# A change to a kernel

A Trainium2 kernel in Tile for eight cores. Each change is traced through the code before it is run; then its result is given, and at the end why.

## The inputs

From the reference program:

~~~python
D_MODEL = 1024
BATCH = 1
SEQ = 1024
DEPTH = 1
POOL_WINDOWS = (2, 4, 8, 16)
POOL_GROUPS = len(POOL_WINDOWS)
POOL_GROUP_DIM = D_MODEL // 8
POOL_WIDTH = POOL_GROUPS * POOL_GROUP_DIM
DN_HEAD_DIM = 128
DN_HEADS = D_MODEL // 128
DN_WIDTH = DN_HEADS * DN_HEAD_DIM
CONV_WIDTH = 4
CHUNK = 64
FFN_HIDDEN = ((8 * D_MODEL // 3) + 127) // 128 * 128
N_SUBLAYERS = 3
RMS_EPS = 1e-6
L2_EPS = 1e-6
MIX_IN_SIZES = (POOL_WIDTH, DN_WIDTH, DN_WIDTH, DN_WIDTH, DN_WIDTH, DN_HEADS, DN_HEADS, D_MODEL, D_MODEL)
MIX_IN_WIDTH = int(sum(MIX_IN_SIZES))
MIX_IN_SPLITS = tuple(int(s) for s in np.cumsum(MIX_IN_SIZES)[:-1])
kernel_name = "hybrid_pool_deltanet_macaron_adaln"
_drawn_inputs = setup_float32
def setup_float32(seed: int = 0) -> dict:
    key = jax.random.key(0)
    ks = jax.random.split(key, 20)
    D, L, F = D_MODEL, DEPTH, FFN_HIDDEN
    def nrm(k, shape, fan_in):
        return jax.random.normal(k, shape, jnp.float32) * fan_in ** -0.5
    x = jax.random.normal(ks[0], (BATCH, SEQ, D), jnp.float32)
    c = jax.random.normal(ks[1], (BATCH, D), jnp.float32)
    ada_w = 0.5 * nrm(ks[2], (L, D, N_SUBLAYERS * 3 * D), D)
    ada_b = 0.01 * jax.random.normal(ks[3], (L, N_SUBLAYERS * 3 * D), jnp.float32)
    norm_g = 1.0 + 0.05 * jax.random.normal(ks[4], (L, N_SUBLAYERS, D), jnp.float32)
    ffn1_w_in = nrm(ks[5], (L, D, 2 * F), D)
    ffn1_w_out = nrm(ks[6], (L, F, D), F)
    ffn2_w_in = nrm(ks[7], (L, D, 2 * F), D)
    ffn2_w_out = nrm(ks[8], (L, F, D), F)
    mix_w_in = nrm(ks[9], (L, D, MIX_IN_WIDTH), D)
    conv_w = nrm(ks[10], (L, CONV_WIDTH, 3 * DN_WIDTH), CONV_WIDTH)
    a_log = jnp.log(jax.random.uniform(ks[11], (L, DN_HEADS), jnp.float32, minval=1.0, maxval=16.0))
    dt = jnp.exp(jax.random.uniform(ks[12], (L, DN_HEADS), jnp.float32,
                                    minval=math.log(1e-3), maxval=math.log(1e-1)))
    dt_bias = dt + jnp.log(-jnp.expm1(-dt))
    dn_norm_g = 1.0 + 0.05 * jax.random.normal(ks[13], (L, DN_HEAD_DIM), jnp.float32)
    pool_w = nrm(ks[14], (L, POOL_GROUPS, POOL_GROUP_DIM, POOL_GROUP_DIM), POOL_GROUP_DIM)
    pool_scale = 1.0 + 0.1 * jax.random.normal(ks[15], (L, POOL_WIDTH), jnp.float32)
    pool_proj = nrm(ks[16], (L, POOL_WIDTH, D), POOL_WIDTH)
    dn_proj = nrm(ks[17], (L, DN_WIDTH, D), DN_WIDTH)
    mix_w_out = nrm(ks[18], (L, D, D), D)
    final_g = 1.0 + 0.05 * jax.random.normal(ks[19], (D,), jnp.float32)
    return {"x": x, "c": c, "ada_w": ada_w, "ada_b": ada_b, "norm_g": norm_g,
            "ffn1_w_in": ffn1_w_in, "ffn1_w_out": ffn1_w_out,
            "ffn2_w_in": ffn2_w_in, "ffn2_w_out": ffn2_w_out,
            "mix_w_in": mix_w_in, "conv_w": conv_w, "a_log": a_log, "dt_bias": dt_bias,
            "dn_norm_g": dn_norm_g, "pool_w": pool_w, "pool_scale": pool_scale,
            "pool_proj": pool_proj, "dn_proj": dn_proj, "mix_w_out": mix_w_out,
            "final_g": final_g}
def setup_float32(seed=0):
    import zlib
    import numpy as np
    out = dict(_drawn_inputs(seed))
    spreads = {}
    factors = {'ada_b': 6.341, 'norm_g': 3.496, 'dn_norm_g': 8.0, 'pool_scale': 3.628}
    for name, (base, spread) in spreads.items():
        noise = np.random.default_rng([zlib.crc32(name.encode()), seed]).standard_normal(out[name].shape)
        drawn = base * np.exp(spread * noise) if base else spread * noise
        out[name] = __import__('jax').numpy.asarray(drawn.astype(out[name].dtype))
    for name, factor in factors.items():
        out[name] = (out[name] * factor).astype(out[name].dtype)
    return out
def setup_inputs():
    return {k: jnp.asarray(v).astype(jnp.bfloat16) for k, v in setup_float32(0).items()}
~~~

## The kernel

This version passes the check below. Parts that the changes do not touch are left out, as marked.

~~~python
import numpy as np
import ml_dtypes
from concourse import mybir
import concourse.bass as bass
AF = mybir.ActivationFunctionType
ALU = mybir.AluOpType
BF = mybir.dt.bfloat16
F32 = mybir.dt.float32
AX = mybir.AxisListType
G8 = [list(range(8))]
ALLC = ("core_a", "core_b", "hbm")
T = 1024
D = 1024
TB = 256
NB = T // TB
NT = TB // 128
HS = 352
MT = [(0, 128), (128, 128), (256, 96)]
# ... lines 19 to 31 left out
def _const_bf():
    p = np.arange(128)
    ident = np.eye(128, dtype=np.float32)
    cols = [ident]
    j = p[:, None]
    i = p[None, :]
    for l in range(7):
        m = ((j >> (l + 1)) == (i >> (l + 1))) & (((j >> l) & 1) == 0) & (((i >> l) & 1) == 1)
        cols.append(m.astype(np.float32))
    return np.concatenate(cols, axis=1).astype(ml_dtypes.bfloat16)
def _const_f32():
    p = np.arange(128)
    ident = np.eye(128, dtype=np.float32)
    upper = (p[:, None] <= p[None, :]).astype(np.float32)
    neg = np.where(p[:, None] <= p[None, :], 0.0, -1e30).astype(np.float32)
    return np.concatenate([ident, upper, neg], axis=1)
def _core_table():
    rows = []
    for r in range(8):
# ... lines 51 to 54 left out
        rows.append(onehot + cont + [1.0 / w] + corr + [0.0] * 4)
    return np.array(rows, dtype=np.float32)
def kernel(tc, ins, outs):
    nc = tc.nc
    out = outs[0]
    mm = nc.tensor.matmul
    from contextlib import ExitStack
    with ExitStack() as es:
        P1 = es.enter_context(tc.tile_pool(name="const", bufs=1))
        PB = es.enter_context(tc.tile_pool(name="blk", bufs=1))
# ... lines 65 to 72 stand in the diff
            return PS.tile([128, 512], F32, name="sml")
        def smlb():
            return PS.tile([128, 1024], BF, name="smlb", tag="sml")
        cbf_d = nc.inline_tensor(_const_bf(), name="cbf_d")
        cf_d = nc.inline_tensor(_const_f32(), name="cf_d")
        ct_d = nc.inline_tensor(_core_table(), name="ct_d")
# ... lines 79 to 146 stand in the diff
        onesf = P1.tile([128, 128], F32, name="onesf")
        onesb = P1.tile([128, 128], BF, name="onesb")
        nc.gpsimd.memset(onesf[:], 1.0)
        nc.gpsimd.memset(onesb[:], 1.0)
        nhalf = P1.tile([128, 8], F32, name="nhalf")
        nc.gpsimd.memset(nhalf[:], -0.5)
        def rsq(dst, src):
            nc.gpsimd.tensor_tensor(dst, src, nhalf[:, 0:src.shape[-1]], ALU.pow)
        strm = [None]
        def exchange(dst, src, kind, pat, st=None):
            with tc.collective(replica_groups=G8, shared_outs=[dst], sems=1, stream=strm[0]) as cc:
# ... lines 158 to 179 stand in the diff
        nc.vector.tensor_copy(rowsT[:], prw[:, 0:96])
        mod = P1.tile([128, 72], F32, name="mod")
        gA = P1.tile([128, 3, 8], F32, name="gA")
        def ada_fin(ar, lo, hi):
            nc.vector.tensor_reduce(mod[:, lo:hi], ar[:].rearrange("p r c -> p c r"), AX.X, ALU.add)
# ... lines 185 to 191 stand in the diff
            return mod[:, s * 24 + k:s * 24 + k + 1]
        ss0 = P1.tile([128, 8], F32, name="ss0")
        rs0 = P1.tile([128, 8], F32, name="rs0")
        h1 = P1.tile([128, 8, T], BF, name="h1")
        xoT = P1.tile([128, T], BF, name="xoT")
        for t in range(8):
            junk = P0.tile([128, 1024], BF, name="junk")
            if t % 2 == 0:
                nc.scalar.activation(junk[:], xn[:, t, :], AF.Square, accum_out=ss0[:, t:t + 1])
            else:
                nc.vector.tensor_tensor_reduce(junk[:], xn[:, t, :], xn[:, t, :], 1.0, 0.0, ALU.mult, ALU.add, ss0[:, t:t + 1])
        for t4 in range(NB):
            tsl = slice(t4 * NT, (t4 + 1) * NT)
            nc.gpsimd.tensor_scalar(rs0[:, tsl], ss0[:, tsl], 1.0 / D, EPS, ALU.mult, ALU.add)
            rsq(rs0[:, tsl], rs0[:, tsl])
            for t in range(t4 * NT, (t4 + 1) * NT):
                nc.vector.tensor_scalar(xn[:, t, :], xn[:, t, :], rs0[:, t:t + 1], None, ALU.mult)
            for k in range(8):
                pt = smlb()
                for tt in range(NT):
                    t = t4 * NT + tt
                    nc.tensor.transpose(pt[:, tt * 128:(tt + 1) * 128], xn[:, t, k * 128:(k + 1) * 128], ident)
                dst = h1[:, k, t4 * TB:(t4 + 1) * TB]
                if k % 2 == 0:
                    nc.vector.tensor_scalar(dst, pt[:, 0:TB], gA[:, 0, k:k + 1], sh(0, k), ALU.mult, ALU.add)
                else:
                    nc.scalar.activation(dst, pt[:, 0:TB], AF.Identity, bias=sh(0, k), scale=gA[:, 0, k:k + 1])
        pxo = smlb()
# ... lines 220 to 238 stand in the diff
        nc.vector.tensor_copy(r2T[:, 0:17], pr2[:, 0:17])
        cdiag = P1.tile([128, 12, 128], BF, name="cdiag")
        for j in range(12):
            nc.vector.tensor_scalar(cdiag[:, j, :], ident, r2T[:, j:j + 1], None, ALU.mult)
        dng = r2T[:, 12:13]
        for g in range(4):
            nc.vector.tensor_scalar(ppj[:, g, :], ppj[:, g, :], r2T[:, 13 + g:14 + g], None, ALU.mult)
        pwT = P0.tile([128, 4, 128], BF, name="pwT")
        ppw = smlb()
        for g in range(4):
            nc.tensor.transpose(ppw[:, g * 128:(g + 1) * 128], plw[:, g, :], ident)
        nc.vector.tensor_copy(pwT[:].rearrange("p g n -> p (g n)"), ppw[:, 0:512])
        wcomb = P1.tile([64, 8, 128], BF, name="wcomb")
        for g2 in range(2):
            pwc = sml()
            for q in range(4):
                r = g2 * 4 + q
                mm(pwc[0:64, q * 128:(q + 1) * 128], lhsT=pwT[:, r // 2, (r % 2) * 64:(r % 2) * 64 + 64], rhs=ppj[:, r // 2, :], start=True, stop=True)
            nc.vector.tensor_copy(wcomb[:, g2 * 4:g2 * 4 + 4, :].rearrange("p g n -> p (g n)"), pwc[0:64, :])
        nalog = P1.tile([128, 1], F32, name="nalog")
        dtb = P1.tile([128, 1], F32, name="dtb")
# ... lines 260 to 272 stand in the diff
            evc[0] += 1
            if evc[0] % 2:
# ... lines 275 to 320 stand in the diff
            nc.vector.tensor_reduce(st[:], xa[:, :, TB:MW].bitcast(F32).rearrange("p r t -> p t r"), AX.X, ALU.add)
            nc.gpsimd.tensor_scalar(st[:], st[:], 1.0 / D, EPS, ALU.mult, ALU.add)
            rsq(st[:], st[:])
            pb = rowbcast(st)
# ... lines 325 to 333 stand in the diff
            def proj(lhs, rows_):
                p = big()
# ... lines 336 to 348 stand in the diff
                for j in range(4):
                    o = t0 + 1 + j
                    mm(p[:, 0:TB], lhsT=cdiag[:, q * 4 + j, :], rhs=qkvr[:, q, o:o + TB], start=(j == 0), stop=(j == 3))
                c_ = PW.tile([128, TB], BF, name="cv%d" % q)
                nc.scalar.activation(c_[:], p[:, 0:TB], AF.Silu)
                cv.append(c_)
# ... lines 355 to 361 stand in the diff
            nc.scalar.activation(sc[:, BETA, :], pbv[:, 0, :], AF.Tanh, scale=0.5)
# ... lines 363 to 377 stand in the diff
            rlast = PW.tile([128, NT], F32, name="rlast")
            nc.vector.tensor_copy(rlast[:], pR[:, 0:TB].rearrange("p (t c) -> p t c", c=128)[:, :, 127])
            nc.vector.tensor_sub(sc[:, EKD, :], rlast[:], sc[:, NGC, :])
            dT = PW.tile([128, TB], F32, name="dT")
            for tt in range(NT):
                nc.vector.scalar_tensor_tensor(dT[:, tt * 128:(tt + 1) * 128], pR[:, tt * 128:(tt + 1) * 128], sc[:, NGC, tt:tt + 1], negm, ALU.subtract, ALU.min)
            DT = PW.tile([128, TB], BF, name="DT")
            eR = PW.tile([128, TB], BF, name="eR")
            eL = PW.tile([128, NT], F32, name="eL")
            nc.scalar.activation(DT[:], dT[:], AF.Exp)
            nc.scalar.activation(eR[:], pR[:, 0:TB], AF.Exp)
            nc.scalar.activation(eL[:], rlast[:], AF.Exp)
            nc.scalar.activation(sc[:, EG, :], sc[:, NGC, :], AF.Exp)
            nc.scalar.activation(sc[:, EKD, :], sc[:, EKD, :], AF.Exp)
            pn = sml()
            for w_, src in ((0, ks), (1, qs)):
                s2 = PW.tile([128, TB], BF, name="s2")
                nc.vector.tensor_tensor(s2[:], src[:], src[:], ALU.mult)
                for tt in range(NT):
                    mm(pn[:, w_ * NT + tt:w_ * NT + tt + 1], lhsT=s2[:, tt * 128:(tt + 1) * 128], rhs=onesb[:, 0:1], start=True, stop=True)
            n2 = PW.tile([128, 2, NT], F32, name="n2")
            nc.vector.tensor_scalar(n2[:].rearrange("p a b -> p (a b)"), pn[:, 0:2 * NT], EPS, None, ALU.add)
            rsq(sc[:, RK, :], n2[:, 0, :])
            rsq(sc[:, RQ, :], n2[:, 1, :])
            nc.vector.tensor_mul(sc[:, BR, :], sc[:, BETA, :], sc[:, RK, :])
            nc.vector.tensor_mul(sc[:, BRR, :], sc[:, BR, :], sc[:, RK, :])
            nc.vector.tensor_mul(sc[:, IRK, :], n2[:, 0, :], sc[:, RK, :])
            nc.vector.tensor_scalar(sc[:, NEK, :], sc[:, EG, :], -1.0, None, ALU.mult)
            nc.vector.tensor_mul(sc[:, KD, :], sc[:, EKD, :], sc[:, RK, :])
# ... lines 407 to 410 left out
            for tt in range(NT):
                nc.tensor.transpose(pv[:, tt * 128:(tt + 1) * 128], vs[:, tt * 128:(tt + 1) * 128], ident)
# ... lines 413 to 415 left out
            for tt in range(NT):
                sl = slice(tt * 128, (tt + 1) * 128)
                nc.scalar.activation(neK[:, tt, :], pk[:, sl], AF.Copy, scale=sc[:, NEK, tt:tt + 1])
                nc.vector.tensor_scalar(kdN[:, tt, :], pk[:, sl], sc[:, KD, tt:tt + 1], None, ALU.mult)
                nc.vector.tensor_scalar(vN[:, tt, :], pv[:, sl], sc[:, IRK, tt:tt + 1], None, ALU.mult)
            qd = PW.tile([128, TB], BF, name="qd")
            nc.vector.tensor_tensor(qd[:], qs[:], eR[:], ALU.mult)
            pKK = sml()
            for tt in range(NT):
                sl = slice(tt * 128, (tt + 1) * 128)
                mm(pKK[:, sl], lhsT=ks[:, sl], rhs=ks[:, sl], start=True, stop=True)
            pKQ = sml()
            for tt in range(NT):
                sl = slice(tt * 128, (tt + 1) * 128)
                mm(pKQ[:, sl], lhsT=ks[:, sl], rhs=qs[:, sl], start=True, stop=True)
            Bm = PW.tile([128, NT, 128], BF, name="Bm")
            KQ = PW.tile([128, NT, 128], BF, name="KQ")
            for tt in range(NT):
                sl = slice(tt * 128, (tt + 1) * 128)
                nc.vector.scalar_tensor_tensor(Bm[:, tt, :], pKK[:, sl], sc[:, BRR, tt:tt + 1], DT[:, sl], ALU.mult, ALU.mult)
                nc.vector.scalar_tensor_tensor(KQ[:, tt, :], pKQ[:, sl], sc[:, RK, tt:tt + 1], DT[:, sl], ALU.mult, ALU.mult)
            def maskd(l, eng):
                ml = PW.tile([128, NT, 128], BF, name="ml")
# ... lines 439 to 471 stand in the diff
            WT = PW.tile([128, NT, 128], BF, name="WT")
            evac(WT[:].rearrange("p a b -> p (a b)"), pW[:, 0:TB])
            pO = big()
            Scur = S_state[0]
            for tt in range(NT):
                sl = slice(tt * 128, (tt + 1) * 128)
                pv_ = sml()
                mm(pv_[:, 0:128], lhsT=Y[:, tt, :], rhs=vN[:, tt, :], start=True, stop=False)
                mm(pv_[:, 0:128], lhsT=WT[:, tt, :], rhs=Scur[:], start=False, stop=True)
                vn = PW.tile([128, 128], BF, name="vn")
                nc.vector.tensor_scalar(vn[:], pv_[:, 0:128], sc[:, BR, tt:tt + 1], None, ALU.mult)
                pS = sml()
                mm(pS[:, 0:128], lhsT=kdN[:, tt, :], rhs=vn[:], start=True, stop=True)
                mm(pO[:, sl], lhsT=Scur[:], rhs=qd[:, sl], start=True, stop=False)
                mm(pO[:, sl], lhsT=vn[:], rhs=KQ[:, tt, :], start=False, stop=True)
                Sn = PW.tile([128, 128], BF, name="Sn")
                nc.vector.scalar_tensor_tensor(Sn[:], Scur[:], eL[:, tt:tt + 1], pS[:, 0:128], ALU.mult, ALU.add)
# ... lines 489 to 491 left out
            nc.scalar.activation(so[:], pO[:, 0:TB], AF.Square)
            pm = sml()
            for tt in range(NT):
                mm(pm[:, tt:tt + 1], lhsT=so[:, tt * 128:(tt + 1) * 128], rhs=onesb[:, 0:1], start=True, stop=True)
            fo = PW.tile([128, NT], F32, name="fo")
            nc.vector.tensor_scalar(sc[:, QSC, :], sc[:, RQ, :], 128.0 ** -0.5, None, ALU.mult)
            nc.vector.tensor_mul(sc[:, TMP, :], sc[:, QSC, :], sc[:, QSC, :])
            nc.vector.tensor_mul(fo[:], sc[:, TMP, :], pm[:, 0:NT])
# ... lines 500 to 508 stand in the diff
            ogm = PW.tile([128, TB], BF, name="ogm")
# ... lines 510 to 516 stand in the diff
            nc.vector.scalar_tensor_tensor(pb_[:, 3:xw], pa[:, 1:xw - 2], ctab[0:64, 8:9], pa[:, 3:xw], ALU.mult, ALU.add)
            nc.vector.scalar_tensor_tensor(pa[:, 7:xw], pb_[:, 3:xw - 4], ctab[0:64, 9:10], pb_[:, 7:xw], ALU.mult, ALU.add)
            nc.vector.scalar_tensor_tensor(pb_[:, 15:xw], pa[:, 7:xw - 8], ctab[0:64, 10:11], pa[:, 15:xw], ALU.mult, ALU.add)
            if b == 0:
                nc.vector.tensor_mul(pb_[:, 16:32], pb_[:, 16:32], ctab[0:64, 12:28])
            pld = PW.tile([64, TB], BF, name="pld")
            nc.vector.scalar_tensor_tensor(pld[:], pb_[:, 16:xw], ctab[0:64, 11:12], base[:, 16:xw], ALU.mult, ALU.subtract)
            pall = PL.tile([64, 8, TB], BF, name="pall")
# ... lines 525 to 533 stand in the diff
                mm(ya[:, 0:TB], lhsT=wcomb[:, r, :], rhs=pall[:, r, :], start=(r == 0), stop=(r == 7))
            m1 = PW.tile([128, TB], BF, name="m1")
            nc.vector.scalar_tensor_tensor(m1[:], tgs[0][:], 1.0, ya[:, 0:TB], ALU.add, ALU.mult)
            exchange(oall[:], ogm[:], "repeat", "R p f -> S p R f")
            yb = big()
            for r in range(8):
                mm(yb[:, 0:TB], lhsT=dnp[:, r, :], rhs=oall[:, r, :], start=(r == 0), stop=(r == 7))
            m2 = PW.tile([128, TB], BF, name="m2")
            nc.vector.scalar_tensor_tensor(m2[:], tgs[1][:], 1.0, yb[:, 0:TB], ALU.add, ALU.mult)
            mg = PW.tile([128, TB], BF, name="mg")
            nc.vector.tensor_add(mg[:], m1[:], m2[:])
            mall = PL.tile([128, 8, TB], BF, name="mall")
            exchange(mall[:], mg[:], "repeat", "R p f -> S p R f")
            px2 = big()
            for r in range(8):
                mm(px2[:, 0:TB], lhsT=mxo[:, r, :], rhs=mall[:, r, :], start=(r == 0), stop=(r == 7))
            x2 = PW.tile([128, MW], BF, name="x2")
# ... lines 551 to 574 stand in the diff
                for r in range(8):
# ... lines 576 to 587 stand in the diff
            nc.gpsimd.tensor_scalar(st[:], st[:], 1.0 / D, EPS, ALU.mult, ALU.add)
# ... lines 589 to 593 stand in the diff
~~~

## The check

Each version is built for the chip and then run in the instruction-level simulator with its race detector on. The run must end, and the outputs must be finite and agree with the reference within bounds. A version can fail by a data race, a semaphore race, a deadlock, NaN or inf, wrong values, a read of memory that it has not written, or a refusal by the build. The simulator fills memory that was never written with NaN and refuses most reads of bytes that still belong to an earlier tile. Tile gives a tile its slot at its first write; tiles of one tag take their slots in the order in which the code first writes them, while other ready work may be reordered; a deadlock over slots is found when the kernel is built.

## Change 1, to the kernel above

~~~diff
--- before.py
+++ after.py
@@ -65,8 +65,11 @@
         PW = es.enter_context(tc.tile_pool(name="work", bufs=2))
         es0 = ExitStack()
         P0 = es0.enter_context(tc.tile_pool(name="start", bufs=1))
-        PP = es.enter_context(tc.tile_pool(name="pbig", bufs=5, space=bass.MemoryType.PSUM))
+        PF = es.enter_context(tc.tile_pool(name="pffn", bufs=3, space=bass.MemoryType.PSUM))
+        PP = es.enter_context(tc.tile_pool(name="pmix", bufs=2, space=bass.MemoryType.PSUM))
         PS = es.enter_context(tc.tile_pool(name="psml", bufs=3, space=bass.MemoryType.PSUM))
+        def ffb():
+            return PF.tile([128, 2, 256], F32, name="ffb")
         def big():
             return PP.tile([128, 512], F32, name="big")
         def sml():
@@ -79,68 +82,82 @@
         pid = nc.sync.partition_id()
         rows = P0.tile([128, 128], BF, name="rows")
         rows2 = P0.tile([32, 128], BF, name="rows2")
-        cbf = P1.tile([128, 8 * 128], BF, name="cbf")
+        c1 = P0.tile([1, 128], BF, name="c1")
+        idt = P1.tile([128, 128], BF, name="idt")
+        cbf = P1.tile([128, 7 * 128], BF, name="cbf")
         cf = P1.tile([128, 3 * 128], F32, name="cf")
         ctab = P1.tile([128, 32], F32, name="ctab")
-        adaw = P0.tile([128, 9216], BF, name="adaw")
+        adaw = [P0.tile([128, n], BF, name="adaw%d" % i) for i, n in enumerate((2048, 4096, 3072))]
         xn = P0.tile([128, 8, 1024], BF, name="xn")
         xo = P0.tile([128, 8, 128], BF, name="xo")
         w1i = P1.tile([128, 8, 2, HS], BF, name="w1i")
         w1o = P1.tile([128, 3, 1024], BF, name="w1o")
         w2i = P1.tile([128, 8, 2, HS], BF, name="w2i")
         w2o = P1.tile([128, 3, 1024], BF, name="w2o")
-        wm = P1.tile([128, 8, 6, 128], BF, name="wm")
-        wx = P1.tile([128, 8, 66], BF, name="wx")
+        wm = P1.tile([128, 8, 834], BF, name="wm")
         dnp = P1.tile([128, 8, 128], BF, name="dnp")
         mxo = P1.tile([128, 8, 128], BF, name="mxo")
         ppj = P0.tile([128, 4, 128], BF, name="ppj")
         plw = P0.tile([128, 4, 128], BF, name="plw")
-        fgb = P1.tile([128, 1024], BF, name="fgb")
+        fgo = P1.tile([128, 128], BF, name="fgo")
         hsc = P0.tile([128, 2], BF, name="hsc")
+        SYNC = mybir.DependencyInfo(mybir.DependencyClass.Sync, mybir.DependencyReason.DATA)
+        hist = []
         sq_ = nc.sync.dma_start
         aq_ = nc.scalar.dma_start
-        aq_(out=cbf[:], in_=cbf_d[:, :])
-        aq_(out=adaw[:, 0:2048], in_=ins["ada_w"][0][:, 0:2048])
+        def ld(out, in_, **kw):
+            d = nc.sync.dma_start(out=out, in_=in_, **kw)
+            if len(hist) >= 3:
+                tc.add_manual_dep(d.ins, hist[-3].ins.name, SYNC, reason="paced load")
+            hist.append(d)
+        aq_(out=c1[:], in_=ins["c"][:, :])
+        aq_(out=adaw[0][:], in_=ins["ada_w"][0][:, 0:2048])
         aq_(out=rows[0:72, :], in_=ins["ada_b"][0].rearrange("(a b) -> a b", b=128))
         aq_(out=rows[72:96, :], in_=ins["norm_g"][0].rearrange("s (a b) -> (s a) b", b=128))
-        for t in range(8):
+        sq_(out=idt[:], in_=cbf_d[:, 0:128])
+        for t in range(4):
             sq_(out=xn[:, t, :], in_=ins["x"][0, t * 128:(t + 1) * 128, :])
-        sq_(out=ctab[:], in_=ct_d[bass.ds(pid, 1), :].partition_broadcast(128))
-        wv = ins["ffn1_w_in"][0].rearrange("(k p) n -> p k n", p=128)
-        w1src = [wv[:, :, bass.ds(pid * HS, HS)], wv[:, :, bass.ds(pid * HS + 2816, HS)]]
-        sq_(out=w1i[:, :, 0, :], in_=w1src[0])
-        sq_(out=w1i[:, :, 1, :], in_=w1src[1])
-        aq_(out=cf[:], in_=cf_d[:, :])
-        sq_(out=xo[:], in_=ins["x"][0].rearrange("(t p) n -> p t n", p=128)[:, :, bass.ds(pid * 128, 128)])
-        def load_wo(dst, src):
-            aq_(out=dst[:, 0:2, :], in_=src[0:256, :].rearrange("(m p) n -> p m n", p=128))
-            aq_(out=dst[0:96, 2, :], in_=src[256:352, :])
-        load_wo(w1o, ins["ffn1_w_out"][0])
-        aq_(out=adaw[:, 2048:9216], in_=ins["ada_w"][0][:, 2048:9216])
-        for pt in range(3):
-            sq_(out=rows2[pt * 4:pt * 4 + 4, :], in_=ins["conv_w"][0][:, bass.ds(pid * 128 + pt * 1024, 128)])
-        sq_(out=rows2[12:13, :], in_=ins["dn_norm_g"][:, :])
-        sq_(out=rows2[13:17, :], in_=ins["pool_scale"][0].rearrange("(a b) -> a b", b=128))
-        sq_(out=hsc[:, 0:1], in_=ins["a_log"][0:1, 0:1].partition_broadcast(128))
-        sq_(out=hsc[:, 1:2], in_=ins["dt_bias"][0:1, 0:1].partition_broadcast(128))
-        mwv = ins["mix_w_in"][0].rearrange("(k p) n -> p k n", p=128)
-        for q, off in enumerate([512, 1536, 2560, 3584, 4624, 5648]):
-            sq_(out=wm[:, :, q, :], in_=mwv[:, :, bass.ds(pid * 128 + off, 128)])
-        sq_(out=wx[:, :, 0:64], in_=mwv[:, :, bass.ds(pid * 64, 64)])
-        sq_(out=wx[:, :, 64:65], in_=mwv[:, :, bass.ds(pid + 4608, 1)], allow_slow_non_contiguous=True)
-        sq_(out=wx[:, :, 65:66], in_=mwv[:, :, bass.ds(pid + 4616, 1)], allow_slow_non_contiguous=True)
-        aq_(out=plw[:], in_=ins["pool_w"][0].rearrange("g c d -> c g d"))
-        aq_(out=ppj[:], in_=ins["pool_proj"][0].rearrange("(g d) n -> d g n", d=128))
-        aq_(out=dnp[:], in_=ins["dn_proj"][0].rearrange("(k p) n -> p k n", p=128))
-        aq_(out=mxo[:], in_=ins["mix_w_out"][0].rearrange("(k p) n -> p k n", p=128))
-        w2v = ins["ffn2_w_in"][0].rearrange("(k p) n -> p k n", p=128)
-        sq_(out=w2i[:, :, 0, :], in_=w2v[:, :, bass.ds(pid * HS, HS)])
-        sq_(out=w2i[:, :, 1, :], in_=w2v[:, :, bass.ds(pid * HS + 2816, HS)])
-        load_wo(w2o, ins["ffn2_w_out"][0])
-        aq_(out=fgb[:], in_=ins["final_g"][:].unsqueeze(0).partition_broadcast(128))
-        ident = cbf[:, 0:128]
+        def loads():
+            wv = ins["ffn1_w_in"][0].rearrange("(k p) n -> p k n", p=128)
+            ld(w1i[:, :, 0, :], wv[:, :, bass.ds(pid * HS, HS)])
+            ld(w1i[:, :, 1, :], wv[:, :, bass.ds(pid * HS + 2816, HS)])
+            for t in range(4, 8):
+                ld(xn[:, t, :], ins["x"][0, t * 128:(t + 1) * 128, :])
+            def load_wo(dst, src):
+                ld(dst[:, 0:2, :], src[0:256, :].rearrange("(m p) n -> p m n", p=128))
+                ld(dst[0:96, 2, :], src[256:352, :])
+            load_wo(w1o, ins["ffn1_w_out"][0])
+            ld(ctab[:], ct_d[bass.ds(pid, 1), :].partition_broadcast(128))
+            ld(xo[:], ins["x"][0].rearrange("(t p) n -> p t n", p=128)[:, :, bass.ds(pid * 128, 128)])
+            ld(adaw[1][:, 0:2048], ins["ada_w"][0][:, 2048:4096])
+            ld(adaw[1][:, 2048:4096], ins["ada_w"][0][:, 4096:6144])
+            mwv = ins["mix_w_in"][0].rearrange("(k p) n -> p k n", p=128)
+            ld(wm[:, :, 768:832], mwv[:, :, bass.ds(pid * 64, 64)])
+            ld(wm[:, :, 832:833], mwv[:, :, bass.ds(pid + 4608, 1)], allow_slow_non_contiguous=True)
+            ld(wm[:, :, 833:834], mwv[:, :, bass.ds(pid + 4616, 1)], allow_slow_non_contiguous=True)
+            for q, off in ((1, 1536), (0, 512), (2, 2560), (3, 3584), (4, 4624), (5, 5648)):
+                ld(wm[:, :, q * 128:(q + 1) * 128], mwv[:, :, bass.ds(pid * 128 + off, 128)])
+            for pt in range(3):
+                ld(rows2[pt * 4:pt * 4 + 4, :], ins["conv_w"][0][:, bass.ds(pid * 128 + pt * 1024, 128)])
+            ld(rows2[12:13, :], ins["dn_norm_g"][:, :])
+            ld(rows2[13:17, :], ins["pool_scale"][0].rearrange("(a b) -> a b", b=128))
+            ld(hsc[:, 0:1], ins["a_log"][0:1, 0:1].partition_broadcast(128))
+            ld(hsc[:, 1:2], ins["dt_bias"][0:1, 0:1].partition_broadcast(128))
+            ld(cf[:], cf_d[:, :])
+            ld(cbf[:], cbf_d[:, 128:1024])
+            ld(plw[:], ins["pool_w"][0].rearrange("g c d -> c g d"))
+            ld(ppj[:], ins["pool_proj"][0].rearrange("(g d) n -> d g n", d=128))
+            ld(dnp[:], ins["dn_proj"][0].rearrange("(k p) n -> p k n", p=128))
+            ld(mxo[:], ins["mix_w_out"][0].rearrange("(k p) n -> p k n", p=128))
+            ld(adaw[2][:], ins["ada_w"][0][:, 6144:9216])
+            w2v = ins["ffn2_w_in"][0].rearrange("(k p) n -> p k n", p=128)
+            ld(w2i[:, :, 0, :], w2v[:, :, bass.ds(pid * HS, HS)])
+            ld(w2i[:, :, 1, :], w2v[:, :, bass.ds(pid * HS + 2816, HS)])
+            load_wo(w2o, ins["ffn2_w_out"][0])
+            ld(fgo[:], ins["final_g"][bass.ds(pid * 128, 128)].unsqueeze(0).partition_broadcast(128))
+        ident = idt[:]
         def lmask(l):
-            return cbf[:, 128 * (l + 1):128 * (l + 2)]
+            return cbf[:, 128 * l:128 * (l + 1)]
         identf = cf[:, 0:128]
         upperf = cf[:, 128:256]
         negm = cf[:, 256:384]
@@ -158,22 +175,21 @@
                 (recv,) = cc.sems
                 inc = cc.remote_dma_broadcast_einops(dst, src, remote_sem=recv, **{kind: pat})
                 cc.wait_inc(recv, inc, acquire=[dst])
+                return cc.last_trigger
         csil = P1.tile([128, 1], BF, name="csil")
-        c1 = P0.tile([1, 128], BF, name="c1")
-        aq_(out=c1[:], in_=ins["c"][:, :])
         pc = smlb()
         nc.tensor.transpose(pc[:, 0:1], c1[:], ident[0:1, 0:1])
         nc.scalar.activation(csil[:], pc[:, 0:1], AF.Silu)
-        def ada_part(lo, hi, nm):
+        def ada_part(aw, lo, hi, nm):
             n = hi - lo
             pa = sml()
             for j in range(n):
-                mm(pa[:, j:j + 1], lhsT=adaw[:, (lo + j) * 128:(lo + j + 1) * 128], rhs=csil[:], start=True, stop=True)
+                mm(pa[:, j:j + 1], lhsT=aw[:, j * 128:(j + 1) * 128], rhs=csil[:], start=True, stop=True)
             am = P0.tile([128, n], F32, name="am" + nm)
             nc.vector.tensor_copy(am[:], pa[:, 0:n])
             ar = P0.tile([128, 8, n], F32, name="ar" + nm)
-            exchange(ar[:], am[:], "repeat", "R p f -> S p R f")
-            return ar
+            trig = exchange(ar[:], am[:], "repeat", "R p f -> S p R f")
+            return ar, trig
         prw = smlb()
         nc.tensor.transpose(prw[:, 0:96], rows[0:96, :], ident[0:96, 0:96])
         rowsT = P1.tile([128, 96], F32, name="rowsT")
@@ -185,7 +201,9 @@
             nc.vector.tensor_add(mod[:, lo:hi], mod[:, lo:hi], rowsT[:, lo:hi])
         def mk_gA(s):
             nc.vector.scalar_tensor_tensor(gA[:, s, :], mod[:, s * 24 + 8:s * 24 + 16], 1.0, rowsT[:, 72 + 8 * s:80 + 8 * s], ALU.add, ALU.mult)
-        ar0 = ada_part(0, 16, "0")
+        ar0, trig0 = ada_part(adaw[0], 0, 16, "0")
+        hist.extend([trig0] * 3)
+        loads()
         ada_fin(ar0, 0, 16)
         mk_gA(0)
         def sh(s, k):
@@ -220,19 +238,35 @@
         for t in range(8):
             nc.tensor.transpose(pxo[:, t * 128:(t + 1) * 128], xo[:, t, :], ident)
         nc.vector.tensor_copy(xoT[:], pxo[:])
-        ar1 = ada_part(16, 72, "1")
-        ada_fin(ar1, 16, 72)
-        mk_gA(1)
-        mk_gA(2)
         hg = P1.tile([128, 3], F32, name="hg")
         tmp8 = P1.tile([128, 8], F32, name="tmp8")
-        for s in range(3):
+        shb = P1.tile([128, 2, 8], BF, name="shb")
+        dg = P1.tile([128, 2, 128], BF, name="dg")
+        def own_gate(s):
             nc.vector.tensor_mul(tmp8[:], mod[:, s * 24 + 16:s * 24 + 24], ctab[:, 0:8])
             nc.vector.tensor_reduce(hg[:, s:s + 1], tmp8[:], AX.X, ALU.add)
-        nc.vector.tensor_scalar(hg[:], hg[:], 0.5, None, ALU.mult)
-        dg = P1.tile([128, 2, 128], BF, name="dg")
+            nc.vector.tensor_scalar(hg[:, s:s + 1], hg[:, s:s + 1], 0.5, None, ALU.mult)
+        def fold(w, tiles, s, nm):
+            nc.vector.tensor_copy(shb[:, s - 1, :], mod[:, s * 24:s * 24 + 8])
+            pb = sml()
+            for j, (o, n) in enumerate(tiles):
+                for k in range(8):
+                    mm(pb[0:n, j:j + 1], lhsT=w[:, k, o:o + n], rhs=shb[:, s - 1, k:k + 1], start=(k == 0), stop=(k == 7))
+            bi = P1.tile([128, 2, len(tiles)], F32, name="bias" + nm)
+            for j, (o, n) in enumerate(tiles):
+                nc.vector.tensor_copy(bi[0:n, 0, j:j + 1], pb[0:n, j:j + 1])
+                nc.vector.tensor_scalar(bi[0:n, 1, j:j + 1], pb[0:n, j:j + 1], 0.5, None, ALU.mult)
+            for k in range(8):
+                nc.vector.tensor_scalar(w[:, k, :], w[:, k, :], gA[:, s, k:k + 1], None, ALU.mult)
+            return bi
+        ar1, _ = ada_part(adaw[1], 16, 48, "1")
+        ada_fin(ar1, 16, 48)
+        mk_gA(1)
+        own_gate(0)
+        own_gate(1)
+        MIXT = [(q * 128, 128) for q in range(6)] + [(768, 66)]
+        FFT = [(u * HS + m0, mn) for u in range(2) for m0, mn in MT]
         nc.vector.tensor_scalar(dg[:, 0, :], ident, hg[:, 0:1], None, ALU.mult)
-        nc.vector.tensor_scalar(dg[:, 1, :], ident, hg[:, 2:3], None, ALU.mult)
         pr2 = smlb()
         nc.tensor.transpose(pr2[:, 0:17], rows2[0:17, :], ident[0:17, 0:17])
         r2T = P1.tile([128, 18], F32, name="r2T")
@@ -260,13 +294,20 @@
         nc.scalar.activation(nalog[:], hsc[:, 0:1], AF.Exp)
         nc.vector.tensor_scalar(nalog[:], nalog[:], -1.0, None, ALU.mult)
         nc.vector.tensor_copy(dtb[:], hsc[:, 1:2])
+        bm = fold(wm, MIXT, 1, "m")
+        ar2, _ = ada_part(adaw[2], 48, 72, "2")
+        ada_fin(ar2, 48, 72)
+        mk_gA(2)
+        own_gate(2)
+        nc.vector.tensor_scalar(dg[:, 1, :], ident, hg[:, 2:3], None, ALU.mult)
+        b2 = fold(w2i[:].rearrange("p k u n -> p k (u n)"), FFT, 2, "f")
         es0.close()
         PL = es.enter_context(tc.tile_pool(name="late", bufs=2, reuse_waits="tile"))
         S = P1.tile([128, 128], BF, name="S")
         nc.gpsimd.memset(S[:], 0.0)
         qkvr = P1.tile([128, 3, T + 4], BF, name="qkvr")
         nc.gpsimd.memset(qkvr[:, :, 0:4], 0.0)
-        xpT = P1.tile([64, T + 16], F32, name="xpT")
+        xpT = P1.tile([66, T + 16], F32, name="xpT")
         nc.gpsimd.memset(xpT[:, 0:16], 0.0)
         evc = [0]
         def evac(dst, src):
@@ -275,46 +316,48 @@
                 nc.vector.tensor_copy(dst, src)
             else:
                 nc.scalar.activation(dst, src, AF.Copy)
-        def ffn_hidden(h, wi):
+        def ffn_hidden(h, wi, bias):
             act = PW.tile([128, 3, TB], BF, name="act")
             for m, (m0, mn) in enumerate(MT):
-                pg = big()
-                for k in range(8):
-                    mm(pg[0:mn, 0:TB], lhsT=wi[:, k, 0, m0:m0 + mn], rhs=h[:, k, :], start=(k == 0), stop=(k == 7))
-                pu = big()
-                for k in range(8):
-                    mm(pu[0:mn, 0:TB], lhsT=wi[:, k, 1, m0:m0 + mn], rhs=h[:, k, :], start=(k == 0), stop=(k == 7))
+                p = ffb()
+                for u in range(2):
+                    for k in range(8):
+                        mm(p[0:mn, u, 0:TB], lhsT=wi[:, k, u, m0:m0 + mn], rhs=h[:, k, :], start=(k == 0), stop=(k == 7))
                 sg = PW.tile([128, TB], BF, name="sg")
-                nc.scalar.activation(sg[0:mn, :], pg[0:mn, 0:TB], AF.Silu)
-                nc.vector.tensor_tensor(act[0:mn, m, :], sg[0:mn, :], pu[0:mn, 0:TB], ALU.mult)
+                if bias is None:
+                    nc.scalar.activation(sg[0:mn, :], p[0:mn, 0, 0:TB], AF.Silu)
+                    nc.vector.tensor_tensor(act[0:mn, m, :], sg[0:mn, :], p[0:mn, 1, 0:TB], ALU.mult)
+                else:
+                    nc.scalar.activation(sg[0:mn, :], p[0:mn, 0, 0:TB], AF.Silu, bias=bias[0:mn, 0, m:m + 1])
+                    nc.vector.scalar_tensor_tensor(act[0:mn, m, :], p[0:mn, 1, 0:TB], bias[0:mn, 0, 3 + m:4 + m], sg[0:mn, :], ALU.add, ALU.mult)
             return act
-        def ffn_out(act, wo, b, nm):
+        def ffn_out(act, wo):
             ai = PW.tile([128, 8, TB], BF, name="a2i")
-            for s in range(8):
-                po = big()
-                for m, (m0, mn) in enumerate(MT):
-                    mm(po[:, 0:TB], lhsT=wo[0:mn, m, s * 128:(s + 1) * 128], rhs=act[0:mn, m, :], start=(m == 0), stop=(m == 2))
-                evac(ai[:, s, :], po[:, 0:TB])
+            for s2 in range(4):
+                po = ffb()
+                for u in range(2):
+                    s_ = s2 * 2 + u
+                    for m, (m0, mn) in enumerate(MT):
+                        mm(po[:, u, 0:TB], lhsT=wo[0:mn, m, s_ * 128:(s_ + 1) * 128], rhs=act[0:mn, m, :], start=(m == 0), stop=(m == 2))
+                evac(ai[:, s2 * 2:s2 * 2 + 2, :], po[:])
             ao = PW.tile([128, 8, TB], BF, name="a2o")
             exchange(ao[:], ai[:], "rearrange", "R p S f -> S p R f")
             return ao
         MW = TB + 2 * NT
-        def send_x(msg):
+        def send_x(msg, tag):
             sqo = PW.tile([128, TB], BF, name="sqo")
             nc.vector.tensor_tensor(sqo[:], msg[:, 0:TB], msg[:, 0:TB], ALU.mult)
             pq = sml()
             for tt in range(NT):
                 mm(pq[:, tt:tt + 1], lhsT=sqo[:, tt * 128:(tt + 1) * 128], rhs=onesb[:, 0:1], start=True, stop=True)
             nc.vector.tensor_copy(msg[:, TB:MW].bitcast(F32), pq[:, 0:NT])
-            xa = PL.tile([128, 8, MW], BF, name="xa")
+            xa = PL.tile([128, 8, MW], BF, name=tag)
             exchange(xa[:].bitcast(F32), msg[:].bitcast(F32), "repeat", "R p f -> S p R f")
             return xa
         def rowbcast(vec):
-            dgt = PW.tile([128, NT, 128], F32, name="dgt")
-            for tt in range(NT):
-                nc.vector.tensor_scalar(dgt[:, tt, :], identf, vec[:, tt:tt + 1], None, ALU.mult)
             pb = sml()
-            mm(pb[:, 0:TB], lhsT=onesf[:], rhs=dgt[:].rearrange("p a b -> p (a b)"), start=True, stop=True)
+            for tt in range(NT):
+                mm(pb[:, tt * 128:(tt + 1) * 128], lhsT=vec[:, tt:tt + 1].broadcast_to([128, 128]), rhs=identf, start=True, stop=True)
             return pb
         def norm_mod(xa, s):
             st = PW.tile([128, NT], F32, name="st")
@@ -325,9 +368,9 @@
             rb = PW.tile([128, TB], BF, name="rb")
             nc.scalar.activation(rb[:], pb[:, 0:TB], AF.Copy)
             h = PL.tile([128, 8, TB], BF, name="hx")
-            for k in range(8):
-                nc.vector.tensor_tensor(h[:, k, :], xa[:, k, 0:TB], rb[:], ALU.mult)
-                nc.vector.tensor_scalar(h[:, k, :], h[:, k, :], gA[:, s, k:k + 1], sh(s, k), ALU.mult, ALU.add)
+            for k4 in range(2):
+                ks_ = slice(k4 * 4, k4 * 4 + 4)
+                nc.vector.tensor_tensor(h[:, ks_, :], xa[:, ks_, 0:TB], rb[:].unsqueeze(1).broadcast_to([128, 4, TB]), ALU.mult)
             return h
         def mixer(b, h, x1):
             t0 = b * TB
@@ -336,13 +379,15 @@
                 for k in range(8):
                     mm(p[0:rows_, 0:TB], lhsT=lhs(k), rhs=h[:, k, :], start=(k == 0), stop=(k == 7))
                 return p
-            px = proj(lambda k: wx[:, k, :], 66)
-            nc.vector.tensor_copy(xpT[:, 16 + t0:16 + t0 + TB], px[0:64, 0:TB])
-            ba = PW.tile([128, TB], F32, name="ba")
-            nc.scalar.activation(ba[64:66, :], px[64:66, 0:TB], AF.Copy)
-            for q in range(3):
-                p = proj(lambda k: wm[:, k, q, :], 128)
-                evac(qkvr[:, q, 4 + t0:4 + t0 + TB], p[:, 0:TB])
+            px = proj(lambda k: wm[:, k, 768:834], 66)
+            nc.vector.tensor_scalar(xpT[:, 16 + t0:16 + t0 + TB], px[0:66, 0:TB], bm[0:66, 0, 6:7], None, ALU.add)
+            for q in (1, 0, 2):
+                p = proj(lambda k: wm[:, k, q * 128:(q + 1) * 128], 128)
+                dst = qkvr[:, q, 4 + t0:4 + t0 + TB]
+                if q == 1:
+                    nc.vector.tensor_scalar(dst, p[:, 0:TB], bm[:, 0, q:q + 1], None, ALU.add)
+                else:
+                    nc.scalar.activation(dst, p[:, 0:TB], AF.Identity, bias=bm[:, 0, q:q + 1])
             cv = []
             for q in (1, 0, 2):
                 p = big()
@@ -355,7 +400,7 @@
             ks, qs, vs = cv
             pba = sml()
             for tt in range(NT):
-                nc.tensor.transpose(pba[:, 2 * tt:2 * tt + 2], ba[64:66, tt * 128:(tt + 1) * 128], identf[64:66, 64:66])
+                nc.tensor.transpose(pba[:, 2 * tt:2 * tt + 2], xpT[64:66, 16 + t0 + tt * 128:16 + t0 + (tt + 1) * 128], identf[64:66, 64:66])
             sc = PW.tile([128, 16, NT], F32, name="sc")
             pbv = pba[:, 0:2 * NT].rearrange("p (t c) -> p c t", c=2)
             BETA, AX_, SP, GG, RK, RQ, BR, BRR, IRK, EG, EKD, NEK, KD, TMP, QSC, NGC = range(16)
@@ -363,15 +408,14 @@
             nc.vector.tensor_scalar(sc[:, BETA, :], sc[:, BETA, :], 1.0, 0.5, ALU.add, ALU.mult)
             nc.vector.tensor_scalar(sc[:, AX_, :], pbv[:, 1, :], dtb[:, 0:1], None, ALU.add)
             nc.vector.scalar_tensor_tensor(sc[:, TMP, :], sc[:, AX_, :], -1.0, sc[:, AX_, :], ALU.mult, ALU.max)
+            nc.scalar.preload_act_table_set("natural_log_exp_and_others")
             nc.scalar.activation(sc[:, SP, :], sc[:, TMP, :], AF.Exp, scale=-1.0)
             nc.scalar.activation(sc[:, SP, :], sc[:, SP, :], AF.Ln, bias=1.0)
             nc.vector.scalar_tensor_tensor(sc[:, SP, :], sc[:, AX_, :], 0.0, sc[:, SP, :], ALU.max, ALU.add)
             nc.vector.tensor_scalar(sc[:, GG, :], sc[:, SP, :], nalog[:, 0:1], None, ALU.mult)
-            gu = PW.tile([128, NT, 128], F32, name="gu")
-            for tt in range(NT):
-                nc.vector.tensor_scalar(gu[:, tt, :], upperf, sc[:, GG, tt:tt + 1], None, ALU.mult)
             pR = sml()
-            mm(pR[:, 0:TB], lhsT=onesf[:], rhs=gu[:].rearrange("p a b -> p (a b)"), start=True, stop=True)
+            for tt in range(NT):
+                mm(pR[:, tt * 128:(tt + 1) * 128], lhsT=sc[:, GG, tt:tt + 1].broadcast_to([128, 128]), rhs=upperf, start=True, stop=True)
             pG = sml()
             mm(pG[:, 0:NT], lhsT=upperf, rhs=sc[:, GG, :], start=True, stop=True)
             nc.vector.tensor_copy(sc[:, NGC, :], pG[:, 0:NT])
@@ -439,33 +483,30 @@
                 eng.tensor_tensor(ml[:], Bm[:], lmask(l).unsqueeze(1).broadcast_to([128, NT, 128]), ALU.mult)
                 return ml
             m0_ = maskd(0, nc.vector)
-            Y = PW.tile([128, NT, 128], BF, name="Y")
-            X = PW.tile([128, NT, 128], BF, name="X")
-            nc.vector.tensor_tensor(Y[:], ident.unsqueeze(1).broadcast_to([128, NT, 128]), m0_[:], ALU.subtract)
+            XY = PW.tile([128, 2, NT, 128], BF, name="XY")
+            nc.vector.tensor_tensor(XY[:, 0], ident.unsqueeze(1).broadcast_to([128, NT, 128]), m0_[:], ALU.subtract)
             pX = smlb()
             for tt in range(NT):
-                nc.tensor.transpose(pX[:, tt * 128:(tt + 1) * 128], Y[:, tt, :], ident)
-            evac(X[:].rearrange("p a b -> p (a b)"), pX[:, 0:TB])
+                nc.tensor.transpose(pX[:, tt * 128:(tt + 1) * 128], XY[:, 0, tt, :], ident)
+            nc.scalar.activation(XY[:, 1].rearrange("p a b -> p (a b)"), pX[:, 0:TB], AF.Copy)
             for l in range(1, 7):
                 ml = maskd(l, nc.gpsimd)
                 pQ = sml()
                 for tt in range(NT):
-                    mm(pQ[:, tt * 128:(tt + 1) * 128], lhsT=ml[:, tt, :], rhs=X[:, tt, :], start=True, stop=True)
+                    mm(pQ[:, tt * 128:(tt + 1) * 128], lhsT=ml[:, tt, :], rhs=XY[:, 1, tt, :], start=True, stop=True)
                 Q = PW.tile([128, NT, 128], BF, name="Q")
                 nc.scalar.activation(Q[:].rearrange("p a b -> p (a b)"), pQ[:, 0:TB], AF.Copy)
-                pY = sml()
+                pXY = sml()
+                nw = 2 if l < 6 else 1
                 for tt in range(NT):
-                    mm(pY[:, tt * 128:(tt + 1) * 128], lhsT=Q[:, tt, :], rhs=Y[:, tt, :], start=True, stop=True)
-                Yn = PW.tile([128, NT, 128], BF, name="Y")
+                    mm(pXY[:, tt * 128:(tt + 1) * 128], lhsT=Q[:, tt, :], rhs=XY[:, 0, tt, :], start=True, stop=True)
                 if l < 6:
-                    pX2 = sml()
                     for tt in range(NT):
-                        mm(pX2[:, tt * 128:(tt + 1) * 128], lhsT=Y[:, tt, :], rhs=Q[:, tt, :], start=True, stop=True)
-                    Xn = PW.tile([128, NT, 128], BF, name="X")
-                    nc.vector.tensor_tensor(Xn[:].rearrange("p a b -> p (a b)"), X[:].rearrange("p a b -> p (a b)"), pX2[:, 0:TB], ALU.subtract)
-                    X = Xn
-                nc.vector.tensor_tensor(Yn[:].rearrange("p a b -> p (a b)"), Y[:].rearrange("p a b -> p (a b)"), pY[:, 0:TB], ALU.subtract)
-                Y = Yn
+                        mm(pXY[:, TB + tt * 128:TB + (tt + 1) * 128], lhsT=XY[:, 0, tt, :], rhs=Q[:, tt, :], start=True, stop=True)
+                XYn = PW.tile([128, 2, NT, 128], BF, name="XY")
+                nc.vector.tensor_tensor(XYn[:, 0:nw].rearrange("p w a b -> p (w a b)"), XY[:, 0:nw].rearrange("p w a b -> p (w a b)"), pXY[:, 0:nw * TB], ALU.subtract)
+                XY = XYn
+            Y = XY[:, 0]
             pW = sml()
             for tt in range(NT):
                 mm(pW[:, tt * 128:(tt + 1) * 128], lhsT=neK[:, tt, :], rhs=Y[:, tt, :], start=True, stop=True)
@@ -500,9 +541,9 @@
             nc.gpsimd.tensor_scalar(fo[:], fo[:], 1.0 / 128, EPS, ALU.mult, ALU.add)
             rsq(fo[:], fo[:])
             nc.vector.tensor_mul(fo[:], fo[:], sc[:, QSC, :])
-            pz = proj(lambda k: wm[:, k, 3, :], 128)
+            pz = proj(lambda k: wm[:, k, 384:512], 128)
             zs = PW.tile([128, TB], BF, name="zs")
-            nc.scalar.activation(zs[:], pz[:, 0:TB], AF.Silu)
+            nc.scalar.activation(zs[:], pz[:, 0:TB], AF.Silu, bias=bm[:, 0, 3:4])
             og = PW.tile([128, TB], BF, name="og")
             nc.vector.scalar_tensor_tensor(og[:], pO[:, 0:TB], dng, zs[:], ALU.mult, ALU.mult)
             pf = rowbcast(fo)
@@ -510,7 +551,7 @@
             nc.vector.tensor_tensor(ogm[:], og[:], pf[:, 0:TB], ALU.mult)
             oall = PL.tile([128, 8, TB], BF, name="oall")
             xw = 16 + TB
-            base = xpT[:, t0:t0 + xw]
+            base = xpT[0:64, t0:t0 + xw]
             pa = PB.tile([64, 16 + TB], F32, name="pa")
             pb_ = PB.tile([64, 16 + TB], F32, name="pb_")
             nc.vector.tensor_tensor(pa[:, 1:xw], base[:, 1:xw], base[:, 0:xw - 1], ALU.add)
@@ -525,9 +566,9 @@
             exchange(pall[:], pld[:], "repeat", "R p f -> S p R f")
             tgs = []
             for q in (4, 5):
-                pg = proj(lambda k: wm[:, k, q, :], 128)
+                pg = proj(lambda k: wm[:, k, q * 128:(q + 1) * 128], 128)
                 tg = PW.tile([128, TB], BF, name="tg%d" % q)
-                nc.scalar.activation(tg[:], pg[:, 0:TB], AF.Tanh, scale=0.5)
+                nc.scalar.activation(tg[:], pg[:, 0:TB], AF.Tanh, scale=0.5, bias=bm[:, 1, q:q + 1])
                 tgs.append(tg)
             ya = big()
             for r in range(8):
@@ -551,24 +592,26 @@
             nc.vector.scalar_tensor_tensor(x2[:, 0:TB], px2[:, 0:TB], hg[:, 1:2], x1[:, 0:TB], ALU.mult, ALU.add)
             return x2
         S_state = [S]
-        for b in range(NB):
-            strm[0] = "blk%d" % b
+        def stage_a(b):
             t0 = b * TB
-            act = ffn_hidden(h1[:, :, t0:t0 + TB], w1i)
-            ao = ffn_out(act, w1o, b, "1")
+            act = ffn_hidden(h1[:, :, t0:t0 + TB], w1i, None)
+            ao = ffn_out(act, w1o)
             px1 = big()
             for r in range(8):
                 mm(px1[:, 0:TB], lhsT=dg[:, 0, :], rhs=ao[:, r, :], start=(r == 0), stop=False)
             mm(px1[:, 0:TB], lhsT=ident, rhs=xoT[:, t0:t0 + TB], start=False, stop=True)
-            x1 = PW.tile([128, MW], BF, name="x1")
+            x1 = PW.tile([128, MW], BF, name="x1", bufs=3)
             evac(x1[:, 0:TB], px1[:, 0:TB])
-            xa = send_x(x1)
+            return x1, send_x(x1, "xa")
+        def stage_b(b, x1, xa):
             h2 = norm_mod(xa, 1)
             x2 = mixer(b, h2, x1)
-            xa2 = send_x(x2)
+            return x2, send_x(x2, "xb")
+        def stage_c(b, x2, xa2):
+            t0 = b * TB
             h3 = norm_mod(xa2, 2)
-            act = ffn_hidden(h3[:], w2i)
-            ao = ffn_out(act, w2o, b, "2")
+            act = ffn_hidden(h3[:], w2i, b2)
+            ao = ffn_out(act, w2o)
             py = big()
             for tt in range(NT):
                 sl = slice(tt * 128, (tt + 1) * 128)
@@ -576,12 +619,12 @@
                     mm(py[:, sl], lhsT=ao[:, r, sl], rhs=dg[:, 1, :], start=(r == 0), stop=False)
                 mm(py[:, sl], lhsT=x2[:, sl], rhs=ident, start=False, stop=True)
             ym = PW.tile([128, MW], BF, name="ym")
-            evac(ym[:, 0:TB], py[:, 0:TB])
+            nc.vector.tensor_tensor(ym[:, 0:TB].rearrange("p (t d) -> p t d", d=128), py[:, 0:TB].rearrange("p (t d) -> p t d", d=128), fgo[:].unsqueeze(1).broadcast_to([128, NT, 128]), ALU.mult)
             jk = PW.tile([128, 128], BF, name="jk")
             yss = ym[:, TB:MW].bitcast(F32)
             for tt in range(NT):
                 nc.scalar.activation(jk[:], py[:, tt * 128:(tt + 1) * 128], AF.Square, accum_out=yss[:, tt:tt + 1])
-            yall = PL.tile([128, 8, MW], BF, name="xa")
+            yall = PL.tile([128, 8, MW], BF, name="yall", bufs=1)
             exchange(yall[:].bitcast(F32), ym[:].bitcast(F32), "repeat", "R p f -> S p R f")
             st = PW.tile([128, NT], F32, name="st")
             nc.vector.tensor_reduce(st[:], yall[:, :, TB:MW].bitcast(F32).rearrange("p r t -> p t r"), AX.X, ALU.add)
@@ -589,5 +632,16 @@
             rsq(st[:], st[:])
             for tt in range(NT):
                 fo_ = PW.tile([128, 8, 128], BF, name="fin")
-                nc.vector.scalar_tensor_tensor(fo_[:], yall[:, :, tt * 128:(tt + 1) * 128], st[:, tt:tt + 1], fgb[:].rearrange("p (r d) -> p r d", d=128), ALU.mult, ALU.mult)
+                nc.vector.tensor_scalar(fo_[:], yall[:, :, tt * 128:(tt + 1) * 128], st[:, tt:tt + 1], None, ALU.mult)
                 nc.sync.dma_start(out=out[0, t0 + tt * 128:t0 + (tt + 1) * 128, :], in_=fo_[:].rearrange("p r d -> p (r d)"))
+        ra, rb_ = {}, {}
+        def run(st, b):
+            strm[0] = "blk%d" % b
+            if st == "a":
+                ra[b] = stage_a(b)
+            elif st == "b":
+                rb_[b] = stage_b(b, *ra[b])
+            else:
+                stage_c(b, *rb_[b])
+        for st, b in (("a", 0), ("a", 1), ("b", 0), ("a", 2), ("b", 1), ("c", 0), ("a", 3), ("b", 2), ("c", 1), ("b", 3), ("c", 2), ("c", 3)):
+            run(st, b)
~~~

### Trace

1. The diff, hunk by hunk.
- Pools: PSUM `big` goes from 5 to 2 slots; new `ffb` with 3.
- Loads: `cbf` splits into `idt` plus seven masks; `adaw` into three tiles; `wx` joins `wm` at columns 768:834; `fgb` becomes `fgo`; loads are paced by `add_manual_dep`.
- `exchange` returns `cc.last_trigger`; `ada_part` takes a tile; `loads()` runs after `ar0`.
- ada runs in three parts; `own_gate` and `fold` are new; `fold` scales `wm` and `w2i` in place and gives `bm` and `b2`.
- `xpT` grows to 66 rows; `ba` goes.
- `ffn_hidden` and `ffn_out` put two groups in one bank; `rowbcast` and `pR` use step-0 weights.
- `norm_mod` drops gain and shift; projections add biases; an activation table is preloaded.
- X and Y merge into `XY`.
- Blocks become stages a, b, c; tags `xa`, `xb`, `yall`; `x1` has 3 slots; the final gain moves ahead of the last exchange.

2. PSUM space. `ffb` is 2·256·4 = 2048 bytes, one bank; 3 + 2 + 3 = 8 banks. This fits exactly.

3. Can two `big` slots deadlock? In the mixer `pO` is held from the state loop until `og`. The only `big` between is `pz`, freed by `zs`, which needs nothing later. `og` then frees `pO`. The gates, `ya`, `yb` and `px2` each drain through an instruction that needs no later `big`: `m1` needs `tgs[0]`, already in SBUF. For `sml`, `pR` ends at `eR`, ahead of `pn`, and `pQ`/`pXY` alternate. No cycle.

4. Do two groups in one `ffb` bank hurt each other? In `ffn_hidden`, u=0 runs k=0..7 to its stop, then u=1 starts. The Trainium skill (PSUM) says a first matmul clears bits over the bank, not data. The u=0 sums are complete by then, and matmuls complete in order. `fold` closes each column j before the next, and `pXY` holds single-matmul groups. `ffn_out` also finishes u=0 first.

5. ada ranges. Tile 0 has 2048 columns = 16 vectors (0..16), tile 1 has 4096 = 32 (16..48), tile 2 has 3072 = 24 (48..72). `aw[:, j*128...]` starts at j=0, matching the split. `own_gate(0)` reads `mod` 16:24 and `own_gate(1)` 40:48, both after `ar1`; `mk_gA(1)` reads 32:40; `mk_gA(2)` 56:64 and `own_gate(2)` 64:72 come after `ar2`. `hg` column s is written and halved before `dg[:, 0]`, `dg[:, 1]` and the mixer read it.

6. Is every loaded tile written before use? `c1`, `adaw[0]`, `rows`, `idt` and `xn` 0..3 load at once. `idt` serves the first transposes. Everything else is in `loads()`, written before its readers in program order, among it `xn` 4..7, `ctab`, `xo`, `rows2`, `hsc`, `plw`, `ppj`, `cf`, `cbf`. `cbf` now takes columns 128:1024 of the table, so `lmask(l)` at 128·l is mask l, and l=6 ends at 896, the tile's width.

7. Can the pacing hang? `hist` begins with three copies of `trig0`, so the first three loads wait for that trigger and load n waits for load n−3. The `ar0` exchange needs only `c1`, `adaw[0]` and `idt`, none of them behind the pacing. Every edge points backwards, provided the first argument is the instruction that waits; the call stores the other by name, which fits that. What `cc.last_trigger` returns is not printed; no fault follows from the printed lines.

8. The fold's algebra. h = g·(x·r) + shift, so W·h = (gW)·(x·r) + W·shift. The matmuls read raw `w`, then `w[:, k, :]` is multiplied in place; Tile tracks that write after read. Input and output are the same addresses, not a partial overlap. `MIXT` has 7 tiles, the last (768, 66), so `bm[0:66, 0, 6:7]` is written in full. `FFT` gives j = 3u + m; the reads `m` and `3 + m`, over `0:mn`, match. Gates use `bi[:, 1]` = half with `scale=0.5`. Zero history in `qkvr[:, :, 0:4]` stays zero, as convolution padding needs, since bias is added only to real tokens.

9. `xpT` rows. The `px` write covers 0:66; the transposes read rows 64:66 with `identf[64:66, 64:66]`, both at partition 64. Pooling reads `xpT[0:64, ...]`. Columns 0:16 are memset. All written before read.

10. Step-0 weights. `vec[:, tt:tt+1].broadcast_to([128, 128])` against `identf` gives out[m, n] = vec[n]; with `upperf` it gives the prefix sum. The partition step remains one row and the later step is 0 inside the row. The Trainium skill names a column-step range for fast weight load, and 0 lies in it; that mode is off for fp32 anyway. Each of the two writes is its own group over 128 columns. Legal.

11. `XY`. At l=1, Y − QᵀY goes to slot 0 and X − YᵀQ to slot 1, as before; `pXY` is 512 fp32, one bank. At l=6, `nw`=1: `XYn[:, 1]` is never written, but only `Y = XY[:, 0]` is read later. Closed.

12. Slots under the schedule a0 a1 b0 a2 b1 c0 a3 b2 c1 b3 c2 c3. `xa`: a2 takes a0's slot after b0 read it; a3 takes a1's after b1. `x1`: three slots, and a3 reuses block 0's after b0. `xb` and `x2`: b2 follows c0, b3 follows c1. `yall` with one slot: its readers precede the next c. The recurrent state and `qkvr` still go through b0, b1, b2, b3. Every core issues the same order, so the exchanges pair up.

13. The final gain. `py` has tokens on partitions and own features free, so `fgo` over 128 features is right. `yss` squares `py`, before the gain. VectorE and ScalarE read one bank, but Tile serializes a same-bank pair. The table preload names a set that the Trainium skill lists with exp and ln; a later function in another set gets its own load.

14. SBUF in bytes, rounded to 32. `const`: 92928. `blk`: 2176. `work`: 30304 per slot without `x1`, twice, plus 3·544 = 62240, taking the left-out `neK`, `kdN`, `vN` and `so` at 512 each. `late`: 5·4160 + 8·4096 = 53568. Sum 210912 against about 208 KiB; about 1,900 remain. The `start` pool, near 45 KB, is smaller than `late` and closed first. It fits narrowly; a hidden tile could change this.

15. Weighing. No certain fault appears. The riskiest new access is the in-place scaling of `wm` and `w2i` beside their bias matmuls, closed by tracked order in `fold`. Remaining doubt lies in the narrow SBUF margin and the unseen trigger handle. The forecast is a pass.

Verdict before the run: it passes the check (chance of passing: 79 in 100).

### Result

The version passed the check.

## Why change 1 passed

A near version deadlocked:

~~~text
concourse.bass_interp.DeadlockException: Deadlock detected!
Tile xa_1997 (needed by I-1998, InstRemoteDMABroadcastHostgenTriggerAnt from kernel.py::174) is waiting for a slot of tag 'xa' (without tag= or offset=, a tile's tag is its name) of pool 'late' (bufs=2); all of that tag's slots are held by xa_1465, xa_1857.
If the tiles on a line above must be live at the same time, raise bufs= for their tag or give some of them another tag.
Core 0, ins I-2000, InstRemoteDMABroadcastHostgenTriggerAnt from kernel.py::176 deadlocked waiting for instruction I-1998, InstRemoteDMABroadcastHostgenTriggerAnt from kernel.py::174 to complete in instruction I-2000
[cut]
~~~

From that version to this one:

~~~diff
--- before.py
+++ after.py
@@ -345,5 +345,5 @@
             return ao
         MW = TB + 2 * NT
-        def send_x(msg):
+        def send_x(msg, tag):
             sqo = PW.tile([128, TB], BF, name="sqo")
             nc.vector.tensor_tensor(sqo[:], msg[:, 0:TB], msg[:, 0:TB], ALU.mult)
@@ -352,5 +352,5 @@
                 mm(pq[:, tt:tt + 1], lhsT=sqo[:, tt * 128:(tt + 1) * 128], rhs=onesb[:, 0:1], start=True, stop=True)
             nc.vector.tensor_copy(msg[:, TB:MW].bitcast(F32), pq[:, 0:NT])
-            xa = PL.tile([128, 8, MW], BF, name="xa")
+            xa = PL.tile([128, 8, MW], BF, name=tag)
             exchange(xa[:].bitcast(F32), msg[:].bitcast(F32), "repeat", "R p f -> S p R f")
             return xa
@@ -603,9 +603,9 @@
             x1 = PW.tile([128, MW], BF, name="x1", bufs=3)
             evac(x1[:, 0:TB], px1[:, 0:TB])
-            return x1, send_x(x1)
+            return x1, send_x(x1, "xa")
         def stage_b(b, x1, xa):
             h2 = norm_mod(xa, 1)
             x2 = mixer(b, h2, x1)
-            return x2, send_x(x2)
+            return x2, send_x(x2, "xb")
         def stage_c(b, x2, xa2):
             t0 = b * TB
@@ -625,5 +625,5 @@
             for tt in range(NT):
                 nc.scalar.activation(jk[:], py[:, tt * 128:(tt + 1) * 128], AF.Square, accum_out=yss[:, tt:tt + 1])
-            yall = PL.tile([128, 8, MW], BF, name="xa")
+            yall = PL.tile([128, 8, MW], BF, name="yall", bufs=1)
             exchange(yall[:].bitcast(F32), ym[:].bitcast(F32), "repeat", "R p f -> S p R f")
             st = PW.tile([128, NT], F32, name="st")
~~~

The easiest place to break was the receive buffers of the `late` pool under the staged order. `run` issues a0, a1, b0, and at the end of b0 `send_x` needs a new tile. At that point the tile of a0 has been read by `norm_mod` in b0, but the tile of a1 waits for b1, and a2 is still to come.

In the near version the tiles of `x1`, of `x2` and `yall` all used tag `xa` with `bufs=2`. After b0 the tag holds a1's tile and b0's tile. The tag's sixth request, that of `yall` in c0 (the first five are those of a0, a1, b0, a2 and b1), finds both slots held, as the message shows: a2's tile is read only in b2 and b1's only in c1, both come after c0 in the code, and although other ready work may be reordered, here neither read freed a slot. The message says this: `xa_1997` waits while `xa_1465, xa_1857` hold all slots, and the remote trigger that needs it cannot go.

Here `send_x(x1, "xa")`, `send_x(x2, "xb")` and `name="yall", bufs=1` part the three uses. In `xa`, a2 takes a0's slot, whose reader in b0 is already issued; a3 takes a1's after b1. In `xb`, b2 follows c0 and b3 follows c1. `yall` is read in full within its own stage. The slot rule comes from the code's tags and the message.

On a chip. No chip run of this version is shown, and a pass in the simulator leaves that open.

The trace in hindsight. The forecast was right. Step 12 decided it: it follows `xa`, `xb` and `yall` through the stage order and finds each reuse behind its reader, which is the point the near version broke.

In step 14 the printed `late` tags recount as five tiles of 4160 bytes (two `xa`, two `xb`, one `yall`) and eight of 4096 (`hx`, `oall`, `pall`, `mall`), so 53568 holds. Its total rests on left-out `neK`, `kdN`, `vN` and `so`, taken as 512 each. Step 7 left what `cc.last_trigger` returns unseen.

The pass settles both doubts for the build and the simulator: the pools fit and the paced loads do not hang.

To carry over. When a loop over blocks is split into stages issued in a skewed order, walk each tile tag through that order and look, for every new tile, for a slot whose last reader is issued earlier; where there is none and the tiles must be live at the same time, split the tag or raise `bufs`.
